# A change to a kernel

A Trainium2 kernel in Tile. Each change is traced through the code before it is run; then its result is given, and at the end why.

## The inputs

From the reference program:

~~~python
D_MODEL = 1024
BATCH = 1
SEQ = 1024
DEPTH = 2
CHUNK = 64
Q_BLOCK = 128
N_MIXERS = 2
ATTN_HEADS = 8
ATTN_HEAD_DIM = D_MODEL // (2 * ATTN_HEADS)
ATTN_V_DIM = 2 * ATTN_HEAD_DIM
ROPE_THETA = 10000.0
LAMBDA_STD = 0.1
D_RNN = D_MODEL
RG_BLOCK = 256
RG_HEADS = D_RNN // RG_BLOCK
CONV_WIDTH = 4
RG_C = 8.0
D_FF = 4 * D_MODEL
NORM_EPS = 1e-6
SUBLN_EPS = 1e-5
kernel_name = "hybrid_diffattn_rglru_streaming"
_first_inputs = setup_inputs
_narrow_inputs = setup_inputs
~~~

The reference program's inputs, by name, type and shape:

~~~text
x: float32 [1, 1024, 1024]
mix_norm_g: float32 [2, 1024]
mlp_norm_g: float32 [2, 1024]
attn_w_qkv: float32 [1, 1024, 3072]
attn_w_o: float32 [1, 1024, 1024]
attn_lq1: float32 [1, 64]
attn_lk1: float32 [1, 64]
attn_lq2: float32 [1, 64]
attn_lk2: float32 [1, 64]
attn_subln_g: float32 [1, 128]
rec_w_x: float32 [1, 1024, 1024]
rec_w_y: float32 [1, 1024, 1024]
rec_conv_w: float32 [1, 4, 1024]
rec_conv_b: float32 [1, 1024]
rec_w_a: float32 [1, 4, 256, 256]
rec_b_a: float32 [1, 1024]
rec_w_i: float32 [1, 4, 256, 256]
rec_b_i: float32 [1, 1024]
rec_lambda: float32 [1, 1024]
rec_w_o: float32 [1, 1024, 1024]
mlp_w1: float32 [2, 1024, 4096]
mlp_w2: float32 [2, 4096, 1024]
final_norm_g: float32 [1024]
~~~

## The kernel

This version passes the check below.

~~~python
import math
from contextlib import ExitStack
import numpy as np
import concourse.bass as bass
import concourse.tile as tile
from concourse import mybir
from concourse.masks import make_identity
F32 = mybir.dt.float32
F32R = mybir.dt.float32r
AF = mybir.ActivationFunctionType
ALU = mybir.AluOpType
AX = mybir.AxisListType
P = 128
D = 1024
S = 1024
NK = D // P
NT = S // P
H = 8
HD = 64
DFF = 4096
CH = 512
EPS = 1e-6
SUBLN_EPS = 1e-5
LAMBDA_INIT = 0.8 - 0.6 * math.exp(-0.3 * 0)
NEG = -3.0e38
def rope_tables():
    inv = np.float32(1.0) / np.power(10000.0, np.arange(0, HD, 2) / HD).astype(np.float32)
    ang = np.arange(S, dtype=np.float32)[:, None] * inv[None, :]
    cos = np.cos(ang.astype(np.float64)).astype(np.float32).T
    sin = np.sin(ang.astype(np.float64)).astype(np.float32).T
    c = np.concatenate([cos, cos, cos, cos], axis=0)
    s = np.concatenate([-sin, sin, -sin, sin], axis=0)
    return np.ascontiguousarray(c), np.ascontiguousarray(s)
class Trunk:
    def __init__(self, ctx, tc, ins, out):
        self.tc, self.nc, self.ins, self.out = tc, tc.nc, ins, out
        self.const = ctx.enter_context(tc.tile_pool(name="const", bufs=1))
        self.big = ctx.enter_context(tc.tile_pool(name="big", bufs=1))
        self.small = ctx.enter_context(tc.tile_pool(name="small", bufs=4))
        self.dram = ctx.enter_context(tc.tile_pool(name="dram", bufs=1, space=bass.MemoryType.DRAM))
        self.ps = ctx.enter_context(tc.tile_pool(name="ps", bufs=1, space=bass.MemoryType.PSUM))
        self.ps1 = ctx.enter_context(tc.tile_pool(name="ps1", bufs=2, space=bass.MemoryType.PSUM))
        self.n = 0
        self.turn = 0
        self.w_lo = None
    def t4(self, name, dt=F32, shape=(P, 1024), tag="T"):
        self.n += 1
        return self.big.tile(list(shape), dt, tag=tag, name=f"{name}_{self.n}", bufs=BUFS[tag])
    def raw(self, src, shape):
        t = self.t4("raw", F32, shape, "R")
        self.nc.sync.dma_start(out=t, in_=src)
        return t
    def sm(self, name, w, bufs=4):
        return self.small.tile([P, w], F32, tag=name, name=name, bufs=bufs)
    def acc2(self):
        self.n += 1
        return self.ps.tile([P, 1024], F32, tag="S", name=f"acc_{self.n}", bufs=2)
    def accg(self):
        self.n += 1
        return self.ps.tile([P, 512], F32, tag="G", name=f"acg_{self.n}", bufs=2)
    def acc1(self):
        self.n += 1
        return self.ps1.tile([P, 512], F32, tag="B", name=f"acb_{self.n}")
    def split(self, src, shape, name, tag="T", hi_eng=None, lo_eng=None):
        nc = self.nc
        hi = self.t4(name + "h", F32R, shape, tag)
        lo = self.t4(name + "l", F32R, shape, tag)
        if hi_eng is None:
            nc.scalar.activation(out=hi, in_=src, func=AF.Copy)
        else:
            hi_eng.tensor_copy(out=hi, in_=src)
        (lo_eng or nc.vector).tensor_tensor(out=lo, in0=src, in1=hi.bitcast(F32), op=ALU.subtract)
        return hi, lo
    def mm3(self, out, lh, ll, rh, rl, start, stop):
        mm = self.nc.tensor.matmul
        mm(out, lh, rh, start=start, stop=False)
        mm(out, lh, rl, start=False, stop=False)
        mm(out, ll, rh, start=False, stop=stop)
    def w_cols(self, w, c0):
        raw = self.raw(w[:, c0 : c0 + P].rearrange("(k p) m -> p k m", p=P), (P, NK, P))
        return self.split(raw, (P, NK, P), "w", "W", lo_eng=self.w_lo)
    def setup(self):
        nc, ins, c = self.nc, self.ins, self.const
        self.ident = c.tile([P, P], F32, name="ident")
        make_identity(nc, self.ident)
        self.ones = c.tile([P, 1], F32, name="ones")
        nc.vector.memset(self.ones, 1.0)
        self.mhalf = c.tile([P, NT], F32, name="mhalf")
        nc.vector.memset(self.mhalf, -0.5)
        warm = c.tile([P, 1], F32, name="warm")
        nc.scalar.activation(out=warm, in_=self.ones, func=AF.Square)
    def load_columns(self, names, part):
        nc, ins, c = self.nc, self.ins, self.const
        rows = self.t4("rows", F32, (P, P))
        at = 0
        for name in names:
            src = ins[name]
            src = src.rearrange("o a (k p) -> (o a k) p", p=P) if len(src.shape) == 3 else src.rearrange("a (k p) -> (a k) p", p=P)
            n = src.shape[0]
            nc.sync.dma_start(out=rows[at : at + n], in_=src)
            self.col[name] = (part, at)
            at += n
        ps = self.acc1()
        nc.tensor.transpose(ps[:, :at], rows[:at], self.ident[:at, :at])
        cols = c.tile([P, at], F32, name=f"cols{part}")
        nc.vector.tensor_copy(out=cols, in_=ps[:, :at])
        self.cols.append(cols)
    def vec(self, name, k, n=1):
        part, at = self.col[name]
        return self.cols[part][:, at + k : at + k + n]
    def lambda_full(self):
        nc, ins = self.nc, self.ins
        l4 = self.t4("l4", F32, (P, 4, HD))
        for i, n in enumerate(("attn_lq1", "attn_lk1", "attn_lq2", "attn_lk2")):
            nc.sync.dma_start(out=l4[:, i, :], in_=ins[n].to_broadcast([P, HD]))
        pr = self.t4("lpr", F32, (P, 2, HD))
        nc.vector.tensor_tensor(out=pr, in0=l4[:, 0::2, :], in1=l4[:, 1::2, :], op=ALU.mult)
        sm = self.sm("lsum", 2, 1)
        nc.vector.tensor_reduce(out=sm, in_=pr, axis=AX.X, op=ALU.add)
        base = self.sm("lbase", 2, 1)
        nc.vector.memset(base, math.e)
        ex = self.sm("lexp", 2, 1)
        nc.gpsimd.tensor_tensor(out=ex, in0=base, in1=sm, op=ALU.pow)
        self.neglam = self.const.tile([P, 1], F32, name="neglam")
        nc.vector.scalar_tensor_tensor(out=self.neglam, in0=ex[:, 1:2], scalar=LAMBDA_INIT, in1=ex[:, 0:1],
                                       op0=ALU.subtract, op1=ALU.subtract)
    def rsqrt_small(self, src, scale, eps, w):
        nc = self.nc
        ms = self.sm("ms", w)
        nc.vector.tensor_scalar(out=ms, in0=src, scalar1=scale, scalar2=eps, op0=ALU.mult, op1=ALU.add)
        r = self.sm("rstd", w)
        nc.gpsimd.tensor_tensor(out=r, in0=ms, in1=self.mhalf[:, :w], op=ALU.pow)
        return r
    def load_rows(self, t, tag):
        xt = self.t4("xt", tag=tag)
        self.nc.sync.dma_start(out=xt, in_=self.ins["x"][0][t * P : (t + 1) * P, :])
        return xt
    def turn_rows(self, t, xt):
        nc = self.nc
        ts = slice(t * P, (t + 1) * P)
        mid = self.t4("xm", F32, (P, 4, P))
        kept = self.t4("xk", F32, (P, NK, P))
        for half, ps in ((0, self.acc2()), (4, self.accg())):
            for k in range(4):
                nc.tensor.transpose(ps[:, k * P : (k + 1) * P], xt[:, (half + k) * P : (half + k + 1) * P], self.ident)
            for k in range(4):
                src, g = ps[:, k * P : (k + 1) * P], self.vec("mix_norm_g", half + k)
                hi, lo = self.xg[half + k][0][:, ts], self.xg[half + k][1][:, ts]
                if half == 0:
                    nc.vector.tensor_scalar(out=hi, in0=src, scalar1=g, scalar2=None, op0=ALU.mult)
                    nc.vector.scalar_tensor_tensor(out=lo, in0=src, scalar=g, in1=hi.bitcast(F32), op0=ALU.mult, op1=ALU.subtract)
                else:
                    m = mid[:, k, :]
                    nc.scalar.activation(out=m, in_=src, func=AF.Copy, scale=g)
                    nc.scalar.activation(out=hi, in_=m, func=AF.Copy)
                    nc.gpsimd.tensor_tensor(out=lo, in0=m, in1=hi.bitcast(F32), op=ALU.subtract)
            nc.vector.tensor_copy(out=kept[:, half : half + 4, :], in_=ps.rearrange("p (k c) -> p k c", c=P)[:, 0:4, :])
        nc.sync.dma_start(out=self.xT.rearrange("(k p) c -> p k c", p=P)[:, :, ts], in_=kept)
    def row_stats(self, t, xt):
        nc = self.nc
        sq = self.t4("xsq")
        nc.scalar.activation(out=sq, in_=xt, func=AF.Square, accum_out=self.ss[:, t : t + 1])
        ms = self.sm("ms", 1)
        nc.vector.tensor_scalar(out=ms, in0=self.ss[:, t : t + 1], scalar1=1.0 / D, scalar2=EPS, op0=ALU.mult, op1=ALU.add)
        nc.gpsimd.tensor_tensor(out=self.rs[:, t : t + 1], in0=ms, in1=self.mhalf[:, :1], op=ALU.pow)
    def scaled_split(self, src, col, hi, lo):
        nc = self.nc
        nc.scalar.activation(out=hi, in_=src, func=AF.Copy, scale=col)
        nc.vector.scalar_tensor_tensor(out=lo, in0=src, scalar=col, in1=hi.bitcast(F32), op0=ALU.mult, op1=ALU.subtract)
    def norm_begin(self):
        self.new_xg = [None] * NK
        self.ssacc = None
    def norm_block(self, k, x, gname, g0):
        nc = self.nc
        hi, lo = self.t4("xgh", F32R), self.t4("xgl", F32R)
        self.scaled_split(x, self.vec(gname, g0 + k), hi, lo)
        self.new_xg[k] = (hi, lo)
        if self.ssacc is None:
            self.ssacc = self.t4("ssacc")
            nc.scalar.activation(out=self.ssacc, in_=x, func=AF.Square)
        else:
            sq = self.t4("sq")
            nc.scalar.activation(out=sq, in_=x, func=AF.Square)
            nc.vector.tensor_tensor(out=self.ssacc, in0=self.ssacc, in1=sq, op=ALU.add)
    def parts_begin(self):
        self.sx, self.z = [None] * 4, [None] * NK
        self.xD = [self.dram.tile([P, S], F32, name=f"x{self.n}_{m}") for m in range(NK)]
        self.ssacc = None
    def parts_block(self, k, gname, g0):
        nc = self.nc
        x = self.x[k]
        nc.sync.dma_start(out=self.xD[k], in_=x)
        z = self.z[k] = self.t4("z")
        nc.scalar.activation(out=z, in_=x, func=AF.Copy, scale=self.vec(gname, g0 + k))
        if self.ssacc is None:
            self.ssacc = self.t4("ssacc")
            nc.scalar.activation(out=self.ssacc, in_=x, func=AF.Square)
        else:
            sq = self.t4("sq")
            nc.scalar.activation(out=sq, in_=x, func=AF.Square)
            nc.gpsimd.tensor_tensor(out=self.ssacc, in0=self.ssacc, in1=sq, op=ALU.add)
        i = k % 4
        b, d = self.z[i], self.z[i + 4]
        if b is None or d is None:
            return
        l, r = slice(0, CH), slice(CH, S)
        t12, t34 = self.t4("t12"), self.t4("t34")
        sub = lambda out, x, y: nc.vector.tensor_tensor(out=out, in0=x, in1=y, op=ALU.subtract)
        sub(t12[:, l], b[:, r], b[:, l])
        sub(t12[:, r], d[:, r], t12[:, l])
        sub(t34[:, l], d[:, r], b[:, r])
        sub(t34[:, r], t12[:, r], d[:, l])
        b11 = self.t4("b11", F32R, (P, 2, CH))
        nc.scalar.activation(out=b11[:, 0], in_=b[:, l], func=AF.Copy)
        nc.vector.tensor_tensor(out=b11[:, 1], in0=b[:, l], in1=b11[:, 0].bitcast(F32), op=ALU.subtract)
        h2, l2 = self.split(d, (P, S), "b2", lo_eng=nc.gpsimd)
        h12, l12 = self.split(t12, (P, S), "t12")
        h34, l34 = self.split(t34, (P, S), "t34")
        self.sx[i] = {"B11": (b11[:, 0], b11[:, 1]), "B21": (h2[:, l], l2[:, l]), "B22": (h2[:, r], l2[:, r]),
                      "T1": (h12[:, l], l12[:, l]), "T2": (h12[:, r], l12[:, r]),
                      "T3": (h34[:, l], l34[:, l]), "T4": (h34[:, r], l34[:, r])}
    def spread(self, r):
        nc = self.nc
        rb = self.t4("rstdb")
        for half in range(2):
            pb = self.acc1()
            for j in range(4):
                t = half * 4 + j
                nc.tensor.matmul(pb[:, j * P : (j + 1) * P], r[:, t : t + 1].to_broadcast([P, P]), self.ident,
                                 start=True, stop=True)
            nc.scalar.activation(out=rb[:, half * CH : (half + 1) * CH], in_=pb, func=AF.Copy)
        return rb
    def norm_later(self):
        nc = self.nc
        ssacc = self.ssacc
        got, cols = [], []
        def columns():
            ps = self.acc1()
            for j in range(NT):
                nc.tensor.matmul(ps[:, j : j + 1], ssacc[:, j * P : (j + 1) * P], self.ones, start=True, stop=True)
            cols.append(self.rsqrt_small(ps[:, :NT], 1.0 / D, EPS, NT))
        def get():
            if not got:
                if not cols:
                    columns()
                got.append(self.spread(cols[0]))
            return got[0]
        get.columns = columns
        return get
    def gemm_steps(self, w, xs, sel, evict, tag=None):
        wh, wl = w
        n = len(xs)
        mm = self.nc.tensor.matmul
        if tag is None:
            self.turn += 1
            tag = "SSG"[self.turn % 3]
        if tag == "S":
            groups = [(self.acc2(), slice(0, S))]
        else:
            groups = [(self.accg(), slice(half * CH, (half + 1) * CH)) for half in range(2)]
        for ps, span in groups:
            parts = [(slice(c - span.start, c - span.start + CH), slice(c, c + CH)) for c in range(span.start, span.stop, CH)]
            for k, (xh, xl) in enumerate(xs):
                a, b = wh[:, k, sel], wl[:, k, sel]
                for pc, cs in parts:
                    mm(ps[:, pc], a, xh[:, cs], start=(k == 0), stop=False)
                    mm(ps[:, pc], a, xl[:, cs], start=False, stop=False)
                for pc, cs in parts:
                    mm(ps[:, pc], b, xh[:, cs], start=False, stop=(k == n - 1))
                if k == n - 1:
                    evict(span, ps)
                yield len(parts)
    def gemm_block(self, w, xs, sel, evict):
        for _ in self.gemm_steps(w, xs, sel, evict):
            pass
    def proj_block(self, w, c0, evict):
        self.gemm_block(self.w_cols(w, c0), self.xg, slice(0, P), evict)
    def load_begin(self):
        nc = self.nc
        self.xg = [(self.t4("xgh", F32R), self.t4("xgl", F32R)) for _ in range(NK)]
        self.oT = [[self.dram.tile([P, S], F32, name=f"o{p}T{h}") for p in "hl"] for h in range(H - 1)]
        self.xT = self.dram.tile([D, S], F32, name="xT")
        self.ss = self.const.tile([P, NT], F32, name="ss0")
        self.rs = self.const.tile([P, NT], F32, name="rs0")
        self.v = []
    def v_weights(self, c):
        w = self.ins["attn_w_qkv"][0]
        return [self.raw(w[k2 * 256 : (k2 + 1) * 256, 2 * D + c * CH : 2 * D + (c + 1) * CH]
                         .rearrange("(k p) m -> p k m", p=P), (P, 2, CH)) for k2 in range(NK // 2)]
    def v_begin(self):
        nc = self.nc
        self.rows = [self.load_rows(0, "T")]
        raws = self.v_weights(0)
        self.rows.append(self.load_rows(1, "T"))
        parts = [self.split(raws[0], (P, 2, CH), "wv", lo_eng=nc.gpsimd)]
        self.turn_rows(0, self.rows[0])
        parts += [self.split(raw, (P, 2, CH), "wv") for raw in raws[1:]]
        self.turn_rows(1, self.rows[1])
        return parts
    def project_v(self, c, parts):
        nc = self.nc
        vt = [self.t4("v", F32, (P, 2, CH)) for _ in range(NT // 2)]
        rows = self.rows
        for t in range(NT):
            ts = slice(t * P, (t + 1) * P)
            ps = self.acc1()
            if c == 0 and t + 2 < NT:
                rows.append(self.load_rows(t + 2, "R"))
            for k in range(NK):
                wh, wl = parts[k // 2]
                xh, xl = self.xg[k]
                self.mm3(ps, xh[:, ts], xl[:, ts], wh[:, k % 2, :], wl[:, k % 2, :], k == 0, k == NK - 1)
            if c == 0:
                if t + 2 < NT:
                    self.turn_rows(t + 2, rows[t + 2])
                self.row_stats(t, rows[t])
            nc.scalar.activation(out=vt[t // 2][:, t % 2, :], in_=ps, func=AF.Copy, scale=self.rs[:, t : t + 1])
            if c and self.held:
                self.held.pop(0)()
        self.v.append(vt)
    def load_rope(self):
        nc = self.nc
        cos, sin = rope_tables()
        self.cos, self.sin = self.t4("cos"), self.t4("sin")
        nc.sync.dma_start(out=self.cos, in_=nc.inline_tensor(cos, name="rope_cos").ap())
        nc.sync.dma_start(out=self.sin, in_=nc.inline_tensor(sin, name="rope_sin").ap())
        rb = self.spread(self.rs)
        nc.vector.tensor_tensor(out=self.cos, in0=self.cos, in1=rb, op=ALU.mult)
        nc.gpsimd.tensor_tensor(out=self.sin, in0=self.sin, in1=rb, op=ALU.mult)
    def swap_halves(self, q):
        sw = self.t4("sw")
        for d in range(4):
            s = d ^ 1
            self.nc.sync.dma_start(out=sw[d * 32 : d * 32 + 32], in_=q[s * 32 : s * 32 + 32])
        return sw
    def rope(self, q, sw, then):
        nc = self.nc
        def add():
            nc.vector.tensor_tensor(out=q, in0=q, in1=sw, op=ALU.add)
            then()
        self.aside(RS, lambda: nc.vector.tensor_tensor(out=q, in0=q, in1=self.cos, op=ALU.mult))
        self.aside(RS, lambda: nc.vector.tensor_tensor(out=sw, in0=sw, in1=self.sin, op=ALU.mult))
        self.aside(RS, add)
    def parts_of(self, q, then):
        nc = self.nc
        h, l = self.t4("qkh", F32R), self.t4("qkl", F32R)
        nc.scalar.activation(out=h, in_=q, func=AF.Copy)
        def low():
            nc.vector.tensor_tensor(out=l, in0=q, in1=h.bitcast(F32), op=ALU.subtract)
            then(h, l)
        self.aside(RL, low)
    def stacked(self, name, first, second, c):
        t = self.t4(name, F32R)
        a, b = ROWS[c]
        self.nc.gpsimd.dma_start(out=t.bitcast(F32)[a], in_=first.bitcast(F32)[a])
        self.nc.gpsimd.dma_start(out=t.bitcast(F32)[b], in_=second.bitcast(F32)[a])
        return t
    def proj_steps(self, h, kind, w, tag):
        t = self.t4(kind)
        scale = HD ** -0.5 if kind == "q" else 1.0
        def evict(cs, ps):
            self.nc.scalar.activation(out=t[:, cs], in_=ps, func=AF.Copy, scale=scale)
        yield from self.gemm_steps(w, self.xg, slice(0, P), evict, tag)
        sw = self.swap_halves(t)
        def stack(hi, lo):
            if kind == "q":
                self.qk[h][0] = [self.stacked("qs", hi, lo, c) for c in range(2)]
            else:
                self.qk[h][1:] = [[self.stacked("ks", *p, c) for c in range(2)] for p in ((hi, lo), (lo, hi))]
        self.rope(t, sw, lambda: self.parts_of(t, stack))
    def scores(self, h, i):
        nc = self.nc
        n = (i + 1) * P
        qs, k1, k2 = self.qk[h]
        sums = self.sm("sums", 2)
        nmax = self.sm("nmax", 2)
        p = [self.t4("p"), self.t4("p")]
        cols = slice(i * P, (i + 1) * P)
        def products(c, out):
            for c0 in range(0, n, CH):
                c1 = min(n, c0 + CH)
                nc.tensor.matmul(out[:, c0:c1], qs[c][:, cols], k2[c][:, c0:c1], start=True, stop=False)
                nc.tensor.matmul(out[:, c0:c1], qs[c][:, cols], k1[c][:, c0:c1], start=False, stop=True)
        def exps(c, src):
            nc.scalar.activation(out=p[c][:, :n], in_=src, func=AF.Exp, bias=nmax[:, c : c + 1],
                                 accum_out=sums[:, c : c + 1])
        if n <= CH:
            ps = self.acc2().rearrange("p (c n) -> p c n", c=2)
            for c in range(2):
                products(c, ps[:, c, :])
            nc.vector.memset(ps[0:64, :, n - 64 : n], NEG)
            nc.vector.tensor_reduce(out=nmax, in_=ps[:, :, :n], axis=AX.X, op=ALU.max, negate=True)
            second = lambda: exps(1, ps[:, 1, :n])
            exps(0, ps[:, 0, :n])
        else:
            pss = []
            for c in range(2):
                ps = self.acc2()
                products(c, ps)
                nc.vector.memset(ps[0:64, n - 64 : n], NEG)
                nc.vector.tensor_reduce(out=nmax[:, c : c + 1], in_=ps[:, :n], axis=AX.X, op=ALU.max, negate=True)
                pss.append(ps)
            second = lambda: exps(1, pss[1][:, :n])
            exps(0, pss[0][:, :n])
        return p, sums, second
    def combine(self, i, p, sums):
        nc = self.nc
        n = (i + 1) * P
        r = self.sm("rsum", 2, 8)
        nc.vector.reciprocal(out=r, in_=sums)
        f = self.sm("fac", 1)
        nc.vector.scalar_tensor_tensor(out=f, in0=sums[:, 0:1], scalar=r[:, 1:2], in1=self.neglam, op0=ALU.mult, op1=ALU.mult)
        nc.vector.scalar_tensor_tensor(out=p[0][:, :n], in0=p[1][:, :n], scalar=f, in1=p[0][:, :n], op0=ALU.mult, op1=ALU.add)
        return p[0], r
    def keys_first(self, i, a):
        nc = self.nc
        aT = self.t4("aT")
        outs = []
        for j0 in range(0, i + 1, 4):
            j1 = min(i + 1, j0 + 4)
            ps = self.acc1()
            for j in range(j0, j1):
                nc.tensor.transpose(ps[:, (j - j0) * P : (j - j0 + 1) * P], a[:, j * P : (j + 1) * P], self.ident)
            outs.append((aT[:, j0 * P : j1 * P], ps[:, : (j1 - j0) * P]))
        return aT, outs
    def weighted(self, h, i, aT, r, o4, ss):
        nc = self.nc
        ps = self.acc1()
        v = self.v[h // 4]
        e = slice((h % 4) * P, (h % 4 + 1) * P)
        for j in range(i + 1):
            nc.tensor.matmul(ps[:, :P], aT[:, j * P : (j + 1) * P], v[j // 2][:, j % 2, e], start=(j == 0), stop=(j == i))
        nc.scalar.activation(out=o4[:, i % 4, :], in_=ps[:, :P], func=AF.Copy, scale=r[:, 0:1])
        sq = self.sm("osq", P, 2)
        nc.scalar.activation(out=sq, in_=o4[:, i % 4, :], func=AF.Square, accum_out=ss[:, i % 4 : i % 4 + 1])
    def subln(self, o4, ss, then):
        r = self.rsqrt_small(ss, 1.0 / P, SUBLN_EPS, 4)
        def scale():
            self.nc.vector.tensor_tensor(out=o4, in0=o4, in1=r[:, :, None].to_broadcast([P, 4, P]), op=ALU.mult)
            self.later(RT, then)
        self.aside(RN, scale)
    def turn_out(self, h, g, o4, o):
        nc = self.nc
        ps = self.acc1()
        for j in range(4):
            nc.tensor.transpose(ps[:, j * P : (j + 1) * P], o4[:, j, :], self.ident)
        cs = slice(g * CH, (g + 1) * CH)
        if o is not None:
            self.scaled_split(ps, self.g08, o[0][:, cs], o[1][:, cs])
        else:
            t, both = self.t4("ot", F32, (P, CH)), self.t4("ohl", F32R, (P, 2, CH))
            nc.scalar.activation(out=t, in_=ps, func=AF.Copy, scale=self.g08)
            nc.scalar.activation(out=both[:, 0, :], in_=t, func=AF.Copy)
            def parts():
                nc.vector.tensor_tensor(out=both[:, 1, :], in0=t, in1=both[:, 0, :].bitcast(F32), op=ALU.subtract)
                for p in range(2):
                    nc.sync.dma_start(out=self.oT[h][p][:, cs], in_=both[:, p, :].bitcast(F32))
            self.aside(R3, parts)
    def later(self, us, fn):
        if self.slot is None:
            fn()
            return
        s = self.slot
        while us > 0:
            us -= 2.8 + 0.65 * ORDER[s % NT]
            s += 1
        self.tasks.setdefault(s, []).append(fn)
    def aside(self, us, fn):
        if self.slot is None:
            self.held.append(fn)
            return
        s = self.slot
        while us > 0:
            us -= 2.8 + 0.65 * ORDER[s % NT]
            s += 1
        self.queue.append((s, fn))
    def run_aside(self, n):
        for at, fn in list(self.queue):
            if n and (at <= self.slot or self.slot >= H * NT):
                self.queue.remove((at, fn))
                fn()
                n -= 1
    def w_proj(self, h, kind):
        return self.w_cols(self.ins["attn_w_qkv"][0], (D if kind == "k" else 0) + h * P)
    def first_head(self):
        self.qk = [[None, None, None] for _ in range(H)]
        self.slot, self.held = None, []
        for kind in "qk":
            for _ in self.proj_steps(0, kind, self.w_proj(0, kind), "S"):
                pass
    def attention(self):
        nc = self.nc
        while self.held:
            self.held.pop(0)()
        self.queue = []
        o = [None] * H
        wo = self.ins["attn_w_o"][0]
        blocks = [(h, kind) for h in range(H) for kind in "qk"]
        def halves(h):
            parts = []
            for p in range(2):
                t = self.t4("o", F32R)
                nc.sync.dma_start(out=t.bitcast(F32), in_=self.oT[h][p])
                parts.append(t)
            return parts
        def ahead(steps, at, box, load):
            for n, step in enumerate(steps):
                if n == at:
                    box.append(load())
                yield step
        def fills():
            box = [self.w_proj(*blocks[2])]
            first = []
            for b in range(2, len(blocks)):
                load = (lambda: self.w_proj(*blocks[b + 1])) if b + 1 < len(blocks) else (lambda: self.w_out(wo, 0, 4, 0))
                if b in OLOAD:
                    first += [halves(h) for h in OLOAD[b]]
                yield from ahead(self.proj_steps(*blocks[b], box.pop(0), "G"), 5, box, load)
            self.x = []
            for m in range(NK):
                at = 3 if m % 2 == 1 and m < NK - 1 else -1
                wt = box[0] if m % 2 == 0 else box.pop(0)
                was = self.raw(self.xT[m * P : (m + 1) * P, :], (P, S))
                self.x.append(self.t4("x"))
                yield from ahead(self.out_block(first, wt, m, m % 2, False, None, "G"), at, box, lambda: self.w_out(wo, 0, 4, (m + 1) * P))
                y = self.x[m]
                self.aside(1, lambda y=y, was=was: nc.vector.tensor_tensor(out=y, in0=y, in1=was, op=ALU.add))
        fill = fills()
        done = 0
        def fill_to(n):
            nonlocal done
            while done < n:
                step = next(fill, None)
                if step is None:
                    break
                done += step
        rate = (FILL_TOTAL - FILL_LEAD - FILL_KEEP) / H
        self.slot, self.tasks = 0, {}
        fill_to(FILL_LEAD)
        work = {}
        LT, LW, LO = LAGS
        os = []
        s = -1
        with self.tc.manual_schedule(engines={EPE, EACT, EDVE, EPOOL}):
            while s + 1 < H * NT or work or self.tasks or self.queue:
                s += 1
                self.slot = s
                h, pos = divmod(s, NT)
                i = ORDER[pos]
                def run(part):
                    f = (sum(map(sum, FILL_PART[:pos])) + sum(FILL_PART[pos][:part])) / sum(map(sum, FILL_PART))
                    if h < H:
                        fill_to(FILL_LEAD + rate * (h + f))
                    else:
                        fill_to(FILL_TOTAL - FILL_KEEP + FILL_KEEP * (3 * pos + part) / (3 * LO))
                os += [halves(g) for g in LATE.get(s - (H - 1) * NT, ())]
                exp2 = None
                if h < H:
                    if pos == 0:
                        if h == H - 1:
                            o[h] = [self.t4("oh", F32R), self.t4("ol", F32R)]
                        o4 = [self.t4("o4", F32, (P, 4, P)) for _ in range(2)]
                        ss = [self.sm("oss", 4) for _ in range(2)]
                    p, sums, exp2 = self.scores(h, i)
                    work[s] = [h, i, p, sums, o4[i // 4], ss[i // 4]]
                run(1)
                if s - LT in work:
                    wk = work[s - LT]
                    wk[2], outs = self.keys_first(wk[1], wk[2])
                    for dst, src in outs:
                        nc.scalar.activation(out=dst, in_=src, func=AF.Copy)
                if exp2:
                    exp2()
                self.run_aside(ASIDE[0])
                for fn in self.tasks.pop(s, ()):
                    fn()
                assert s not in self.tasks
                run(2)
                if s - LW in work:
                    wk = work.pop(s - LW)
                    self.weighted(*wk)
                    if wk[1] % 4 == 3:
                        self.later(1, lambda wk=wk: self.subln(wk[4], wk[5], lambda: self.turn_out(wk[0], wk[1] // 4, wk[4], o[wk[0]])))
                run(3)
                if s in work:
                    wk = work[s]
                    wk[2], wk[3] = self.combine(wk[1], wk[2], wk[3])
                self.run_aside(ASIDE[1] if h < H else 4)
            for _ in fill:
                pass
            self.run_aside(len(self.queue))
            self.slot = None
        self.os = os + [halves(h) for h in range(4 + len(os), H - 1)] + [o[H - 1]]
        self.w_lo = None
    def w_out(self, w, r0, nb, c0):
        width = 1024 // nb
        raw = self.raw(w[r0 : r0 + nb * P, c0 : c0 + width].rearrange("(k p) m -> p k m", p=P), (P, nb, width))
        return self.split(raw, (P, nb, width), "wo", "W", lo_eng=self.w_lo)
    def out_block(self, blocks, wt, m, j, add=True, done=None, tag=None):
        nc = self.nc
        def evict(cs, ps):
            if add:
                nc.vector.tensor_tensor(out=self.x[m][:, cs], in0=self.x[m][:, cs], in1=ps, op=ALU.add)
            else:
                nc.scalar.activation(out=self.x[m][:, cs], in_=ps, func=AF.Copy)
        yield from self.gemm_steps(wt, blocks, slice(j * P, (j + 1) * P), evict, tag)
        if done is not None:
            done(m)
    def out_group(self, blocks, w, r0, done=None, order=tuple(range(NK)), first=None, beside=()):
        nb = len(blocks)
        per = NK // nb
        wt = {} if first is None else {order[0] // per: first}
        beside = iter(beside)
        for m in order:
            g = m // per
            if g not in wt:
                wt[g] = self.w_out(w, r0, nb, g * per * P)
            for _ in self.out_block(blocks, wt[g], m, m % per, done=done):
                pass
            next(beside, lambda: None)()
    def pair_weights(self, w1, i):
        nc = self.nc
        top, low = (self.raw(w1[:, c : c + P].rearrange("(k p) m -> p k m", p=P), (P, NK, P)) for c in (i * P, DFF // 2 + i * P))
        a, b = slice(0, 4), slice(4, 8)
        s12, s34 = self.t4("s12", F32, (P, NK, P)), self.t4("s34", F32, (P, NK, P))
        sub = lambda out, x, y, op=ALU.subtract: nc.vector.tensor_tensor(out=out, in0=x, in1=y, op=op)
        th, tl = self.split(top, (P, NK, P), "wt", "W" if i else "T", lo_eng=nc.gpsimd)
        sub(s12[:, a], low[:, a], low[:, b], ALU.add)
        sub(s12[:, b], s12[:, a], top[:, a])
        sub(s34[:, a], top[:, a], low[:, a])
        sub(s34[:, b], top[:, b], s12[:, b])
        lw = self.t4("wl", F32R, (P, 2, 4, P))
        nc.scalar.activation(out=lw[:, 0], in_=low[:, b], func=AF.Copy)
        nc.vector.tensor_tensor(out=lw[:, 1], in0=low[:, b], in1=lw[:, 0].bitcast(F32), op=ALU.subtract)
        h12, l12 = self.split(s12, (P, NK, P), "ws")
        h34, l34 = self.split(s34, (P, NK, P), "ws")
        return {"A11": (th[:, a], tl[:, a]), "A12": (th[:, b], tl[:, b]), "A22": (lw[:, 0], lw[:, 1]),
                "S1": (h12[:, a], l12[:, a]), "S2": (h12[:, b], l12[:, b]),
                "S3": (h34[:, a], l34[:, a]), "S4": (h34[:, b], l34[:, b])}
    def hidden_pair(self, w, i, rb, before):
        nc = self.nc
        mm = nc.tensor.matmul
        steps = (("A11", "B11"), ("A12", "B21"), ("S2", "T2"), ("S3", "T3"), ("S1", "T1"), ("S4", "B22"), ("A22", "T4"))
        p1, p2, p4 = self.acc1(), self.accg(), self.accg()
        p67, p53 = self.acc2(), self.acc2()
        l, r = slice(0, CH), slice(CH, S)
        banks = (p1, p2, p67[:, l], p67[:, r], p53[:, l], p53[:, r], p4)
        def product(n, k, first, last):
            a, b = steps[n]
            (ah, al), (bh, bl) = w[a], self.sx[k][b]
            mm(banks[n], ah[:, k], bh, start=first, stop=False)
            mm(banks[n], ah[:, k], bl, start=False, stop=False)
            mm(banks[n], al[:, k], bh, start=False, stop=last)
        def add(out, x, y, op=ALU.add):
            nc.vector.tensor_tensor(out=out, in0=x, in1=y, op=op)
        t = self.t4("mt")
        top, low = self.t4("ct"), self.t4("cl")
        u2, u3 = t[:, l], t[:, r]
        def done(n):
            if n == 0:
                nc.scalar.activation(out=u2, in_=p1, func=AF.Copy)
            elif n == 1:
                add(top[:, l], u2, p2)
            elif n == 2:
                add(u2, u2, banks[2])
            elif n == 3:
                add(u3, u2, banks[3])
            elif n == 4:
                add(top[:, r], u2, banks[4])
                add(low[:, r], u3, banks[4])
            elif n == 5:
                add(top[:, r], top[:, r], banks[5])
            else:
                add(low[:, l], u3, p4, ALU.subtract)
        for n in range(7):
            for k in range(4):
                product(n, k, k == 0, k == 3)
            done(n)
            if n in before:
                before[n]()
        def finish():
            for c in (top, low):
                nc.gpsimd.tensor_tensor(out=c, in0=c, in1=rb(), op=ALU.mult)
            for c, b in ((top, i), (low, i + 16)):
                nc.scalar.activation(out=c, in_=c, func=AF.Relu)
                nc.scalar.activation(out=c, in_=c, func=AF.Square)
                nc.sync.dma_start(out=self.hid[b], in_=c)
        return finish
    def hidden_load(self, hs, b):
        hs.append(self.split(self.raw(self.hid[b], (P, S)), (P, S), "h", lo_eng=self.nc.gpsimd if b % 2 else self.nc.vector))
    def mlp_first(self, layer):
        self.w = self.pair_weights(self.ins["mlp_w1"][layer], 0)
    def mlp(self, layer, done, last):
        nc = self.nc
        w1, w2 = self.ins["mlp_w1"][layer], self.ins["mlp_w2"][layer]
        rb = self.norm_later()
        self.hid = [self.dram.tile([P, S], F32, name=f"hid{layer}_{b}") for b in range(DFF // P)]
        hs = []
        for i in range(16):
            now = self.w
            if i + 1 < 16:
                self.w = self.pair_weights(w1, i + 1)
            else:
                for b in range(GROUPS[0][0], sum(GROUPS[0])):
                    self.hidden_load(hs, b)
                first = self.w_out(w2, GROUPS[0][0] * P, GROUPS[0][1], 0)
            before = {RB_AT[0]: rb.columns, RB_AT[1]: finish} if i == 1 else {}
            finish = self.hidden_pair(now, i, rb, before)
            if i:
                finish()
        self.x = []
        def load_x(n):
            for m in range(len(self.x), min(n, NK)):
                self.x.append(self.t4("x"))
                nc.sync.dma_start(out=self.x[m], in_=self.xD[m])
        load_x(2)
        for g, (b0, nb) in enumerate(GROUPS):
            now, hs = hs, []
            if g + 1 < len(GROUPS):
                nxt = [lambda b=b, hs=hs: self.hidden_load(hs, b) for b in range(GROUPS[g + 1][0], sum(GROUPS[g + 1]))]
                if g == 0:
                    nxt = [lambda m=m, f=f: (load_x(m + 3), f()) for m, f in enumerate(nxt)]
                self.out_group(now, w2, b0 * P, first=first, beside=nxt)
            elif last:
                self.final_group(now, w2, b0 * P)
            else:
                self.out_group(now, w2, b0 * P, done)
            first = None
    def final_group(self, hs, w, r0):
        nc = self.nc
        gb = self.raw(self.ins["final_norm_g"][None, :].to_broadcast([P, D]), (P, D))
        ws = []
        for f in range(4):
            raw = self.raw(w[r0 + f * P : r0 + (f + 1) * P, :], (P, D))
            ws.append(self.split(raw, (P, D), "w2"))
        def turned(t):
            a = self.t4("xn")
            for k0 in (0, 4):
                ps = self.accg()
                for k in range(4):
                    nc.tensor.transpose(ps[:, k * P : (k + 1) * P], self.x[k0 + k][:, t * P : (t + 1) * P], self.ident)
                nc.scalar.activation(out=a[:, k0 * P : (k0 + 4) * P], in_=ps, func=AF.Copy)
            return a
        xn = []
        for t in range(NT):
            ts = slice(t * P, (t + 1) * P)
            if t + 1 < NT:
                ps = self.acc2()
                parts = [(slice(c, c + CH), ps[:, c : c + CH]) for c in (0, CH)]
            else:
                parts = [(slice(a, b), bank()[:, : b - a]) for a, b, bank in zip(TAIL, TAIL[1:], (self.acc1, self.acc1, self.accg, self.accg))]
            for cs, ps in parts:
                for f in range(4):
                    self.mm3(ps, hs[f][0][:, ts], hs[f][1][:, ts], ws[f][0][:, cs], ws[f][1][:, cs], f == 0, f == 3)
            if t == 0:
                xn.append(turned(0))
            if t + 1 < NT:
                xn.append(turned(t + 1))
            y, sq = self.t4("fy"), self.t4("fsq")
            ss = self.sm("fss", len(parts))
            for c, (cs, ps) in enumerate(parts):
                nc.vector.tensor_tensor(out=xn[t][:, cs], in0=xn[t][:, cs], in1=ps, op=ALU.add)
                nc.scalar.activation(out=sq[:, cs], in_=xn[t][:, cs], func=AF.Square, accum_out=ss[:, c : c + 1])
                nc.vector.tensor_tensor(out=y[:, cs], in0=xn[t][:, cs], in1=gb[:, cs], op=ALU.mult)
            st = self.sm("fst", 1)
            nc.vector.tensor_reduce(out=st, in_=ss, axis=AX.X, op=ALU.add)
            r = self.rsqrt_small(st, 1.0 / D, EPS, 1)
            for c in range(2):
                cs = slice(c * CH, (c + 1) * CH)
                if c:
                    nc.scalar.activation(out=y[:, cs], in_=y[:, cs], func=AF.Copy, scale=r)
                else:
                    nc.vector.tensor_scalar(out=y[:, cs], in0=y[:, cs], scalar1=r, scalar2=None, op0=ALU.mult)
                (nc.sync if c == 0 else nc.scalar).dma_start(out=self.out[0, ts, cs], in_=y[:, cs])
    def rec_constants(self):
        nc = self.nc
        lam = self.vec("rec_lambda", 0, 8)
        neg = self.sm("rc_n", 8, 1)
        nc.vector.tensor_scalar(out=neg, in0=lam, scalar1=-1.0, scalar2=None, op0=ALU.mult)
        na = self.sm("rc_a", 8, 1)
        nc.vector.tensor_tensor(out=na, in0=lam, in1=neg, op=ALU.min)
        base = self.sm("rc_b", 8, 1)
        nc.vector.memset(base, math.e)
        e = self.sm("rc_e", 8, 1)
        nc.gpsimd.tensor_tensor(out=e, in0=base, in1=na, op=ALU.pow)
        d = self.sm("rc_d", 8, 1)
        nc.vector.tensor_scalar(out=d, in0=e, scalar1=2.0, scalar2=None, op0=ALU.add)
        nc.vector.reciprocal(out=d, in_=d)
        z = self.sm("rc_z", 8, 1)
        nc.vector.tensor_tensor(out=z, in0=e, in1=d, op=ALU.mult)
        z2 = self.sm("rc_z2", 8, 1)
        nc.vector.tensor_tensor(out=z2, in0=z, in1=z, op=ALU.mult)
        s = self.sm("rc_s", 8, 1)
        nc.vector.tensor_scalar(out=s, in0=z2, scalar1=1.0 / 21, scalar2=None, op0=ALU.mult)
        for m in range(19, 1, -2):
            nc.vector.scalar_tensor_tensor(out=s, in0=s, scalar=1.0 / m, in1=z2, op0=ALU.add, op1=ALU.mult)
        nc.vector.scalar_tensor_tensor(out=s, in0=s, scalar=1.0, in1=z, op0=ALU.add, op1=ALU.mult)
        mx = self.sm("rc_m", 8, 1)
        nc.vector.tensor_scalar(out=mx, in0=neg, scalar1=0.0, scalar2=4.0, op0=ALU.max, op1=ALU.mult)
        self.sp4 = self.const.tile([P, 8], F32, name="sp4")
        nc.vector.scalar_tensor_tensor(out=self.sp4, in0=s, scalar=8.0, in1=mx, op0=ALU.mult, op1=ALU.add)
        self.nsp8 = self.const.tile([P, 8], F32, name="nsp8")
        nc.vector.tensor_scalar(out=self.nsp8, in0=self.sp4, scalar1=-2.0, scalar2=None, op0=ALU.mult)
    def conv(self, wx, c, rb):
        nc = self.nc
        xp = self.t4("xp")
        def evict(cs, ps):
            nc.vector.tensor_tensor(out=xp[:, cs], in0=ps, in1=rb()[:, cs], op=ALU.mult)
        self.proj_block(wx, c * P, evict)
        xb = self.t4("xb")
        cw = lambda i: self.vec("rec_conv_w", i * 8 + c)
        nc.scalar.activation(out=xb, in_=xp, func=AF.Identity, scale=cw(3), bias=self.vec("rec_conv_b", c))
        for i in range(3):
            d = 3 - i
            nc.vector.scalar_tensor_tensor(out=xb[:, d:], in0=xp[:, : S - d], scalar=cw(i), in1=xb[:, d:],
                                           op0=ALU.mult, op1=ALU.add)
        return xb, self.split(xb, (P, S), "xb", lo_eng=nc.vector)
    def gelu2(self, wy, c, rb):
        nc = self.nc
        y = self.t4("y")
        def evict(cs, ps):
            nc.vector.tensor_tensor(out=y[:, cs], in0=ps, in1=rb()[:, cs], op=ALU.mult)
        self.proj_block(wy, c * P, evict)
        t = self.t4("gt")
        nc.scalar.activation(out=t, in_=y, func=AF.Square, scale=math.sqrt(0.044715))
        nc.vector.scalar_tensor_tensor(out=t, in0=t, scalar=1.0, in1=y, op0=ALU.add, op1=ALU.mult)
        nc.scalar.activation(out=t, in_=t, func=AF.Tanh, scale=math.sqrt(2.0 / math.pi))
        nc.vector.scalar_tensor_tensor(out=y, in0=t, scalar=1.0, in1=y, op0=ALU.add, op1=ALU.mult)
        return y
    def gate(self, w, g, xs, sel, name, b):
        nc = self.nc
        t = self.t4(name)
        def evict(cs, ps):
            nc.scalar.activation(out=t[:, cs], in_=ps, func=AF.Sigmoid, bias=b)
        self.gemm_block((w[0][:, g], w[1][:, g]), xs, sel, evict)
        return t
    def lru(self, r, ig, c, xb):
        nc = self.nc
        T = self.t4("T")
        nc.scalar.activation(out=T, in_=r, func=AF.Tanh, scale=self.sp4[:, c : c + 1])
        nc.scalar.activation(out=r, in_=r, func=AF.Exp, scale=self.nsp8[:, c : c + 1])
        nc.scalar.activation(out=r, in_=r, func=AF.Copy, scale=0.5, bias=0.5)
        w = self.t4("w")
        nc.vector.scalar_tensor_tensor(out=w, in0=T, scalar=1.0, in1=r, op0=ALU.add, op1=ALU.mult)
        nc.vector.scalar_tensor_tensor(out=w, in0=w, scalar=2.0, in1=r, op0=ALU.subtract, op1=ALU.mult)
        nc.scalar.activation(out=r, in_=T, func=AF.Sqrt, scale=4.0)
        nc.vector.scalar_tensor_tensor(out=T, in0=T, scalar=1.0, in1=w, op0=ALU.subtract, op1=ALU.mult)
        nc.vector.tensor_tensor(out=ig, in0=ig, in1=xb, op=ALU.mult)
        nc.vector.scalar_tensor_tensor(out=r, in0=r, scalar=-1.0, in1=w, op0=ALU.mult, op1=ALU.mult)
        nc.vector.tensor_tensor(out=r, in0=r, in1=ig, op=ALU.mult)
        nc.vector.tensor_tensor_scan(out=w, data0=T, data1=r, initial=0.0, op0=ALU.mult, op1=ALU.add)
        return w
    def recurrent(self, done):
        nc, ins = self.nc, self.ins
        wx, wy, wo = ins["rec_w_x"][0], ins["rec_w_y"][0], ins["rec_w_o"][0]
        self.xg = self.new_xg
        rb = self.norm_later()
        ys = []
        for n in range(4):
            rg = self.t4("raw", F32, (P, 2, 2, 256), "R")
            for gi, g in enumerate(("rec_w_a", "rec_w_i")):
                nc.sync.dma_start(out=rg[:, gi], in_=ins[g][0, n].rearrange("(k p) m -> p k m", p=P))
            wg = self.split(rg, (P, 2, 2, 256), "wg")
            xbs, xss, gates, parts, hs = [], [], [], [], []
            def lrus(at, n, only=None):
                for j in range(2) if only is None else (only,):
                    if LRU_AT[n][j] == at:
                        hs.append(self.lru(*parts[j]))
            for j in range(2):
                xb, xs = self.conv(wx, 2 * n + j, rb)
                xbs.append(xb)
                xss.append(xs)
            gates.append(self.gelu2(wy, 2 * n, rb))
            for j in range(2):
                c = 2 * n + j
                sel = slice(j * P, (j + 1) * P)
                r = self.gate(wg, 0, xss, sel, "r", self.vec("rec_b_a", c))
                ig = self.gate(wg, 1, xss, sel, "ig", self.vec("rec_b_i", c))
                parts.append((r, ig, c, xbs[j]))
                lrus("A", n, j)
            lrus("B", n)
            gates.append(self.gelu2(wy, 2 * n + 1, rb))
            lrus("C", n)
            for k, many in OUT_AT[n]:
                self.out_group(sum(ys[k : k + many], []), wo, k * 256)
            lrus("D", n)
            ys.append([])
            for j in range(2):
                nc.vector.scalar_tensor_tensor(out=hs[j], in0=gates[j], scalar=0.5, in1=hs[j], op0=ALU.mult, op1=ALU.mult)
                ys[n].append(self.split(hs[j], (P, S), "ys"))
        k, many = OUT_AT[4]
        self.out_group(sum(ys[k : k + many], []), wo, k * 256, done, beside=[lambda: self.mlp_first(1)])
        self.w_lo = None
    def run(self, ctx):
        nc, tc = self.nc, self.tc
        self.setup()
        self.col, self.cols = {}, []
        self.load_columns(("mix_norm_g",), 0)
        self.load_begin()
        self.project_v(0, self.v_begin())
        self.load_columns(("mlp_norm_g", "rec_conv_w", "rec_conv_b", "rec_b_a", "rec_b_i", "rec_lambda", "attn_subln_g"), 1)
        self.g08 = self.const.tile([P, 1], F32, name="g08")
        self.nc.vector.tensor_scalar(out=self.g08, in0=self.vec("attn_subln_g", 0), scalar1=1.0 - LAMBDA_INIT,
                                     scalar2=None, op0=ALU.mult)
        self.lambda_full()
        self.load_rope()
        parts = [self.split(raw, (P, 2, CH), "wv") for raw in self.v_weights(1)]
        self.first_head()
        self.project_v(1, parts)
        self.rec_constants()
        self.attention()
        wo = self.ins["attn_w_o"][0]
        self.parts_begin()
        self.mlp_first(0)
        self.out_group(self.os, wo, 512, lambda m: self.parts_block(m, "mlp_norm_g", 0), ORDER_A)
        def to_rec(m):
            if m == 0:
                self.norm_begin()
            self.norm_block(m, self.x[m], "mix_norm_g", 8)
        self.mlp(0, to_rec, False)
        def to_mlp(m):
            if m == 0:
                self.parts_begin()
            self.parts_block(m, "mlp_norm_g", 8)
        self.recurrent(to_mlp)
        self.mlp(1, None, True)
RS, RL, RN, RT, R3 = (10, 2, 3, 2, 3)
ASIDE = (1, 1)
LAGS = (1, 2, 4)
FILL_PART = [(1.24, 1.17, 0.33), (0.74, 1.39, 0.4), (0.52, 1.0, 0.14), (0.74, 1.26, 0.4), (0.74, 1.0, 0.56), (0.79, 0.94, 0.37), (0.89, 1.18, 0.4), (1.04, 1.23, 0.4)]
ORDER = (4, 5, 6, 7, 0, 1, 2, 3)
ROWS = ((slice(0, HD), slice(HD, P)), (slice(HD, P), slice(0, HD)))
EPE, EACT, EDVE, EPOOL = (getattr(mybir.EngineType, e) for e in ("PE", "Activation", "DVE", "Pool"))
FILL_TOTAL, FILL_LEAD, FILL_KEEP = (288, 30, 10)
OLOAD = {13: (0,), 14: (1, 2), 15: (3,)}
LRU_AT = ('BB', 'DD', 'AB', 'BB')
ORDER_A = (0, 1, 4, 5, 2, 3, 6, 7)
OUT_AT = ((), ((0, 1),), (), ((1, 1),), (2, 2))
LATE = {7: (4,)}
TAIL = (0, CH, 768, S)
RB_AT = (0, 2)
GROUPS = ((0, 4), (4, 8), (16, 8), (24, 8), (12, 4))
BUFS = {"R": 4, "W": 4, "T": 46}
_INS = ["x", "mix_norm_g", "mlp_norm_g", "attn_w_qkv", "attn_w_o", "attn_lq1", "attn_lk1", "attn_lq2", "attn_lk2",
        "attn_subln_g", "rec_w_x", "rec_w_y", "rec_conv_w", "rec_conv_b", "rec_w_a", "rec_b_a", "rec_w_i", "rec_b_i",
        "rec_lambda", "rec_w_o", "mlp_w1", "mlp_w2", "final_norm_g"]
def build(tc, ins, out):
    with ExitStack() as ctx:
        Trunk(ctx, tc, ins, out).run(ctx)
def kernel(**inputs):
    import concourse.bacc as bacc
    from concourse.bass_utils import run_bass_kernel_spmd
    nc = bacc.Bacc("TRN2", target_bir_lowering=False, num_devices=1, dynamic_dma_scratch_size=1024)
    arrays, ins = {}, {}
    for name in _INS:
        a = np.ascontiguousarray(inputs[name])
        arrays[f"in_{name}_dram"] = a
        ins[name] = nc.dram_tensor(f"in_{name}_dram", a.shape, mybir.dt.from_np(a.dtype), kind="ExternalInput").ap()
    out = nc.dram_tensor("out_dram", (1, S, D), F32, kind="ExternalOutput").ap()
    with tile.TileContext(nc, schedule_with_timeline_sim=True) as tc:
        build(tc, ins, out)
    r = run_bass_kernel_spmd(nc, [arrays], core_ids=[0])
    return r.results[0]["out_dram"]
~~~

## The check

Each version is built for the chip and then run in the instruction-level simulator with its race detector on. The run must end, and the outputs must be finite and agree with the reference within bounds. A version can fail by a data race, a semaphore race, a deadlock, NaN or inf, wrong values, a read of memory that it has not written, or a refusal by the build. The simulator fills memory that was never written with NaN and refuses most reads of bytes that still belong to an earlier tile. Tile gives a tile its slot at its first write; tiles of one tag take their slots in the order in which the code first writes them, while other ready work may be reordered; a deadlock over slots is found when the kernel is built.

## Change 1, to the kernel above

~~~diff
--- before.py
+++ after.py
@@ -414,7 +414,7 @@
         return p[0], r
     def keys_first(self, i, a):
         nc = self.nc
-        aT = self.t4("aT")
+        aT = self.t4("aT", tag="X")
         outs = []
         for j0 in range(0, i + 1, 4):
             j1 = min(i + 1, j0 + 4)
@@ -803,7 +803,7 @@
         nc.vector.tensor_scalar(out=self.nsp8, in0=self.sp4, scalar1=-2.0, scalar2=None, op0=ALU.mult)
     def conv(self, wx, c, rb):
         nc = self.nc
-        xp = self.t4("xp")
+        xp = self.t4("xp", tag="X")
         def evict(cs, ps):
             nc.vector.tensor_tensor(out=xp[:, cs], in0=ps, in1=rb()[:, cs], op=ALU.mult)
         self.proj_block(wx, c * P, evict)
@@ -821,7 +821,7 @@
         def evict(cs, ps):
             nc.vector.tensor_tensor(out=y[:, cs], in0=ps, in1=rb()[:, cs], op=ALU.mult)
         self.proj_block(wy, c * P, evict)
-        t = self.t4("gt")
+        t = self.t4("gt", tag="X")
         nc.scalar.activation(out=t, in_=y, func=AF.Square, scale=math.sqrt(0.044715))
         nc.vector.scalar_tensor_tensor(out=t, in0=t, scalar=1.0, in1=y, op0=ALU.add, op1=ALU.mult)
         nc.scalar.activation(out=t, in_=t, func=AF.Tanh, scale=math.sqrt(2.0 / math.pi))
@@ -940,7 +940,7 @@
 TAIL = (0, CH, 768, S)
 RB_AT = (0, 2)
 GROUPS = ((0, 4), (4, 8), (16, 8), (24, 8), (12, 4))
-BUFS = {"R": 4, "W": 4, "T": 46}
+BUFS = {"R": 4, "W": 4, "X": 4, "T": 42}
 _INS = ["x", "mix_norm_g", "mlp_norm_g", "attn_w_qkv", "attn_w_o", "attn_lq1", "attn_lk1", "attn_lq2", "attn_lk2",
         "attn_subln_g", "rec_w_x", "rec_w_y", "rec_conv_w", "rec_conv_b", "rec_w_a", "rec_b_a", "rec_w_i", "rec_b_i",
         "rec_lambda", "rec_w_o", "mlp_w1", "mlp_w2", "final_norm_g"]
~~~

### Trace

1. Hunks in order.
   - `keys_first`: `aT` moves from tag "T" to "X".
   - `conv`: `xp` moves to "X".
   - `gelu2`: `gt` moves to "X".
   - `BUFS`: "X" gets 4 slots, "T" falls from 46 to 42.

   Shapes, PSUM tiles and engines are unchanged.

2. Space. Before: 4+4+46 = 54 slots of 4096 B. After: 4+4+4+42 = 54. The sum is equal, so placement closes.

3. Are four X slots enough? `aT` of slot s is written at s+1 and last read by `weighted` at s+2, so about two are live. In `recurrent`, `xp` is last read by the third tap of `conv`, and `gt` by the last line of `gelu2`, so one is live at a time. X closes. The open question is whether tiles left in T ever need more than 42.

4. Before attention. During `project_v(1)`: xg 16, v up to 8, cos/sin 2, wv parts 8, q/k and their `sw` at most 4, plus high parts. At t=5 this is 16+7+2+8+5 = 38. At the last held item the parts have had their last matmul, giving about 34. This phase closes.

5. Fill timing. `rate` = (288-30-10)/8 = 31, and a q or k block is 16 steps. At head 0 the fill starts at 30. In slot 4, `run(2)` targets 30+31*11.07/18.87 = 48.2, so q2 finishes and its rope goes to slot 7 (2.8+3.45+4.1 covers 10). Slot 7 runs its two multiplies, slot 8 its add, slot 9 its `low`, which makes two `qs` for head 2.

6. Head 1, slots 8 to 15. k2 ends at step 64, passed in slot 8; its three rope calls are due at slot 10. Slot 10 runs two of them. Slot 11 runs the add, which writes `kh` and queues `low` for slot 12, then the `parts` of head 0's first turn-out. Head 0's i=3 is weighted in slot 9, `subln` runs in slot 10, and its `scale` is queued ahead of `low`. Slot 12 therefore runs `scale` in the first `run_aside`, and `low` with the k `stack` in the second, after `combine`. Meanwhile `run(3)` of slot 12 targets 61+19.1 = 80.1, so q3 and its `sw` have been written.

7. Tiles of T live when the fourth `ks` of head 2 is first written:
   - xg 16 (later projections), v 8, cos and sin 2: 26
   - head 1 `qs` and `ks`, read in slots 13 to 15: 6, making 32
   - head 2 `qs` 2 and `ks` 4: 38
   - `kh`, `kl`, read by that very `stacked` DMA: 40
   - q3 and its `sw`: 42
   - `o4` of head 1 for i 4..7, which still wants i=7: 43
   - `o4` of head 0 for i 0..3, whose transpose is in slot 13: 44
   - `p[0]` of slot 12: 45

   With one waiting `aT` the old count is 46, exactly the old "T": 46. Now it is 45 against 42.

8. Can another engine release tiles while `ks` waits? The `stacked` DMA is issued by `nc.gpsimd` and blocks Pool. Inside `manual_schedule` the four compute engines keep code order. ACT next reaches `exps(0, ...)` of slot 13, which first writes a later T tile, so it waits behind `ks`. PE can still run slot 13's `products` (an S tile is free after slot 12's exps), then transpose `p[0]` of slot 12 into one B tile, releasing it: 44. The slot 13 task `turn_out` transposes head 0's `o4` into the second B tile, since `scale` already ran on DVE: 43. Then `weighted` calls `self.acc1()` a third time. Pool `ps1` has `bufs=2`, and both B tiles wait for ACT copies behind the blocked exp. PE stops there, before the products of slots 14 and 15, so head 1's six stacked tiles stay held.

9. The remaining 43. Head 1's `o4` needs `weighted` of i=7, which is that stopped call. q3 and `sw` need slot 15 rope on DVE, behind `combine` of slot 13, which needs the blocked exps. xg, v, cos and sin have later readers. `kh` and `kl` need the waiting DMA itself. So 43 tiles need slots and 42 exist, and the cycle is Pool on slot, slot on PE/DVE, those on ACT, ACT on Pool's tile.

10. Does the same happen earlier in head 0? At slot 5 the k stack counts 44: 26+6+2+4+2+2+1+1. There PE meets only `keys_first` and `weighted` as B users before slot 7's products, so it can release head 0's six tiles. That one may escape; head 1 does not: its last products are in slot 15, behind the `weighted` call where PE stops.

11. Data hazards: the moved tiles keep their readers and engines, and Tile orders slot reuse. No value changes.

12. Ranking: the slot shortage in head 1 follows from code order and fixed counts, not from timing. No other fault was found. The forecast is a deadlock over T slots, met when the kernel is built.

Verdict before the run: it deadlocks (chance of passing: 6 in 100).

### Result

The version deadlocked.

~~~text
DeadlockException: Deadlock detected!
Tile raw_495_3197 (needed by I-3198, InstDMACopy from kernel.py::51) is waiting for a slot of tag 'R' of pool 'big' (bufs=4); all of that tag's slots are held by raw_316_2167, raw_360_2412, raw_406_2686, raw_451_2937.
Tile acb_312_2129 (needed by I-2130, InstMatmult from kernel.py::432) is waiting for a slot of tag 'B' of pool 'ps1' (bufs=2); all of that tag's slots are held by acb_308_2113, acb_309_2117.
Tile ks_303_2094 (needed by I-2095, InstDMACopy from kernel.py::355) is waiting for a slot of tag 'T' of pool 'big' (bufs=42); all of that tag's slots are held by cos_95_723, ks_221_1637, ks_222_1640, ks_223_1643, ks_224_1646, ks_300_2085, ks_301_2088, ks_302_2091, o4_241_1745, q_251_1794, qkh_286_1990, qkl_287_1991, qs_218_1607, qs_219_1610, qs_262_1850, qs_263_1853, sin_96_724, sw_296_2068, v_124_890, v_125_891, v_126_892, v_127_893, v_41_220, v_42_221, v_43_222, v_44_223, xgh_11_97, xgh_13_99, xgh_15_101, xgh_17_103, xgh_3_89, xgh_5_91, xgh_7_93, xgh_9_95, xgl_10_96, xgl_12_98, xgl_14_100,  [cut]
If the tiles on a line above must be live at the same time, raise bufs= for their tag or give some of them another tag.
  line 960, in kernel: with tile.TileContext(nc, schedule_with_timeline_sim=True) as tc:
~~~

## Trying a fix

Step 9 found it. `ks_303` waits for T (`bufs=42`), the fourth key stack of head 2, while `acb_308` and `acb_309` hold both B slots. 43 tiles need 42 slots. Four X slots are two too many: `aT` needs two. At T 44, head 5 then needs `OLOAD` delayed, since 45 tiles would stay.

~~~diff
--- before.py
+++ after.py
@@ -933,5 +933,5 @@
 EPE, EACT, EDVE, EPOOL = (getattr(mybir.EngineType, e) for e in ("PE", "Activation", "DVE", "Pool"))
 FILL_TOTAL, FILL_LEAD, FILL_KEEP = (288, 30, 10)
-OLOAD = {13: (0,), 14: (1, 2), 15: (3,)}
+OLOAD = {14: (0,), 15: (1, 2, 3)}
 LRU_AT = ('BB', 'DD', 'AB', 'BB')
 ORDER_A = (0, 1, 4, 5, 2, 3, 6, 7)
@@ -941,5 +941,5 @@
 RB_AT = (0, 2)
 GROUPS = ((0, 4), (4, 8), (16, 8), (24, 8), (12, 4))
-BUFS = {"R": 4, "W": 4, "X": 4, "T": 42}
+BUFS = {"R": 4, "W": 4, "X": 2, "T": 44}
 _INS = ["x", "mix_norm_g", "mlp_norm_g", "attn_w_qkv", "attn_w_o", "attn_lq1", "attn_lk1", "attn_lq2", "attn_lk2",
         "attn_subln_g", "rec_w_x", "rec_w_y", "rec_conv_w", "rec_conv_b", "rec_w_a", "rec_b_a", "rec_w_i", "rec_b_i",
~~~

The sum stays 54 slots. Head 1 needs 43 T tiles at its tightest wait and now has 44. `aT` is read one slot after its write, so two X slots suffice. In head 5 the later loads take four tiles off the key stack of head 6, leaving about 41. The risk is block 15, where six loads queue ahead of `exp2`; the products of slot 47 can still free six tiles. A miscounted wait there or in `recurrent` remains possible. Chance of passing: 77 in 100.

The patched version passed the check.

The pass shows that 44 T slots, two X slots and the later loads complete the build and the check; the patched version was not run on a chip. It does not prove that head 5 needs the `OLOAD` hunk, which no run tested alone. The patch cures the shortage and keeps the X tag. It gives up two X slots and the earlier start of the loads for heads 0 to 2.

## Why change 1 failed

The rule is given with the check: tiles of one tag are first written in code order, and a later one waits until a slot is free. A wait closes only if the in-order engines, or a DMA, can still reach a last access that frees a slot. Before the change `"T": 46` protected these lines, since `aT` and the stacked tiles drew on one pool, and any slot that `aT` left idle could serve a `ks`.

On a chip. The build stops while the instructions are being ordered, so no program exists and nothing reaches a chip.

The trace in hindsight. Steps 7 to 9 decided it, and they hold. Step 8's third `self.acc1()` matches the B line of the message.

The slot arithmetic recounts: 18.87 in all, 48.2 in slot 4, 80.1 in slot 12. Step 2's sum of 54 slots recounts too, and the message reports no shortage of space. The result settles step 10's "may escape", since the stop came at head 2's stack and not at head 1's. Step 3 puts about two `aT` live, and the patched version passed with two X slots. The trace did not foresee the R line, which is likely a prefetch stalled behind the same cycle.

To carry over. When slots are moved from a shared tag to a new one, count the live tiles of the old tag at its peak in every phase, not only where the moved tiles live. At that peak, follow each in-order engine to see whether it can reach the last reads that would free a slot, including through PSUM tags with two slots.
